# A change to a kernel

A Trainium2 kernel in Tile for eight cores. Each change is traced through the code before it is run; then its result is given, and at the end why.

## The inputs

From the reference program:

~~~python
D_MODEL = 1024
BATCH = 1
SEQ = 256
DEPTH = 1
EPS = 1e-6
PLE_DIM = 256
ATTN_HEADS = 16
HEAD_DIM = 64
ATTN_WIDTH = ATTN_HEADS * HEAD_DIM
MOBA_BLOCK = 256
MOBA_TOPK = 3
Q_CHUNK = 32
SSM_INNER = 2 * D_MODEL
SSM_HEADDIM = 64
SSM_HEADS = SSM_INNER // SSM_HEADDIM
SSM_GROUPS = 4
SSM_STATE = 128
SSM_CONV = 4
SSM_CHUNK = 128
CONV_DIM = SSM_INNER + 2 * SSM_GROUPS * SSM_STATE
DT_MIN = 0.001
DT_MAX = 0.1
D_FF = -(-8 * D_MODEL // (3 * 256)) * 256
IN_SPLITS = (ATTN_WIDTH, ATTN_WIDTH, ATTN_WIDTH, SSM_INNER, CONV_DIM, SSM_HEADS, D_MODEL, D_MODEL)
IN_DIM = sum(IN_SPLITS)
IN_OFFSETS = tuple(np.cumsum(IN_SPLITS)[:-1].tolist())
kernel_name = "hybrid_moba_mamba2_gated_block"
_drawn_inputs = setup_float32
def setup_float32(seed: int = 0) -> dict:
    key = jax.random.key(0)
    ks = jax.random.split(key, 24)
    f32 = jnp.float32
    def normal(k, shape, scale):
        return jax.random.normal(k, shape, f32) * scale
    def gain(k, shape):
        return 1.0 + 0.02 * jax.random.normal(k, shape, f32)
    dt0 = jnp.exp(jax.random.uniform(ks[9], (DEPTH, SSM_HEADS), f32, math.log(DT_MIN), math.log(DT_MAX)))
    return {
        "x": normal(ks[0], (BATCH, SEQ, D_MODEL), 1.0),
        "p": normal(ks[1], (DEPTH, BATCH, SEQ, PLE_DIM), 1.0),
        "ln1_g": gain(ks[2], (DEPTH, D_MODEL)),
        "w_in": normal(ks[3], (DEPTH, D_MODEL, IN_DIM), D_MODEL ** -0.5),
        "q_norm_g": gain(ks[4], (DEPTH, HEAD_DIM)),
        "k_norm_g": gain(ks[5], (DEPTH, HEAD_DIM)),
        "w_o_attn": normal(ks[6], (DEPTH, ATTN_WIDTH, D_MODEL), ATTN_WIDTH ** -0.5),
        "conv_w": normal(ks[7], (DEPTH, SSM_CONV, CONV_DIM), SSM_CONV ** -0.5),
        "conv_b": normal(ks[8], (DEPTH, CONV_DIM), 0.02),
        "dt_bias": dt0 + jnp.log(-jnp.expm1(-dt0)),
        "a_log": jnp.log(jax.random.uniform(ks[10], (DEPTH, SSM_HEADS), f32, 1.0, 16.0)),
        "d_skip": gain(ks[11], (DEPTH, SSM_HEADS)),
        "ssm_norm_g": gain(ks[12], (DEPTH, SSM_INNER)),
        "w_o_ssm": normal(ks[13], (DEPTH, SSM_INNER, D_MODEL), SSM_INNER ** -0.5),
        "w_out": normal(ks[14], (DEPTH, D_MODEL, D_MODEL), D_MODEL ** -0.5),
        "ln2_g": gain(ks[15], (DEPTH, D_MODEL)),
        "w_gate_up": normal(ks[16], (DEPTH, D_MODEL, 2 * D_FF), D_MODEL ** -0.5),
        "w_down": normal(ks[17], (DEPTH, D_FF, D_MODEL), D_FF ** -0.5),
        "ln3_g": gain(ks[18], (DEPTH, D_MODEL)),
        "w_ple_gate": normal(ks[19], (DEPTH, D_MODEL, D_MODEL), D_MODEL ** -0.5),
        "w_ple_proj": normal(ks[20], (DEPTH, PLE_DIM, D_MODEL), PLE_DIM ** -0.5),
    }
def setup_float32(seed=0):
    import zlib
    import numpy as np
    out = dict(_drawn_inputs(seed))
    spreads = {}
    factors = {'ln1_g': 3.549,
     'q_norm_g': 8.0,
     'k_norm_g': 8.0,
     'conv_b': 4.29,
     'd_skip': 7.98,
     'ssm_norm_g': 6.063,
     'ln2_g': 4.598,
     'ln3_g': 8.0}
    for name, (base, spread) in spreads.items():
        noise = np.random.default_rng([zlib.crc32(name.encode()), seed]).standard_normal(out[name].shape)
        drawn = base * np.exp(spread * noise) if base else spread * noise
        out[name] = __import__('jax').numpy.asarray(drawn.astype(out[name].dtype))
    for name, factor in factors.items():
        out[name] = (out[name] * factor).astype(out[name].dtype)
    return out
def setup_inputs():
    return {k: jnp.asarray(v).astype(jnp.bfloat16) for k, v in setup_float32(0).items()}
~~~

## The kernel

This version passes the check below.

~~~python
import contextlib
import concourse.bass as bass
from concourse import mybir
BF = mybir.dt.bfloat16
FH = mybir.dt.float16
F32 = mybir.dt.float32
AF = mybir.ActivationFunctionType
OP = mybir.AluOpType
AX = mybir.AxisListType
NEG = -1.0e30
EPS = 1e-6
SH = ("core_a", "core_b", "hbm")
def input_shard_spec():
    return {
        "w_o_attn": (None, SH, None),
        "w_o_ssm": (None, SH, None),
        "w_down": (None, SH, None),
        "dt_bias": (None, SH),
        "a_log": (None, SH),
        "d_skip": (None, SH),
        "ssm_norm_g": (None, SH),
    }
def kernel(tc, ins, outs):
    nc = tc.nc
    G = [list(range(8))]
    out = outs[0][0]
    x = ins["x"][0]
    V, S, P, T = nc.vector, nc.scalar, nc.gpsimd, nc.tensor
    D = nc.sync
    pid = D.partition_id()
    with (
        tc.sbuf_pool(name="sb", bufs=1) as pool,
        tc.tile_pool(name="ps", bufs=8, space=bass.MemoryType.PSUM) as pp,
        contextlib.ExitStack() as stk,
    ):
        def sb(shape, dt, name):
            return pool.tile(shape, dt, name=name)
        nps = [0]
        def psum(shape, dt=F32):
            nps[0] += 1
            return pp.tile(shape, dt, name=f"p{nps[0]}", tag="b")
        def bc(ap, axis, n):
            a = ap.unsqueeze(axis)
            shp = list(a.shape)
            shp[axis] = n
            return a.to_broadcast(shp)
        def table(name):
            return S.preload_act_table_set(name)
        def after(later, earlier, kind=mybir.DependencyClass.NoSync):
            li = getattr(later, "ins", later)
            ei = getattr(earlier, "ins", earlier)
            tc.add_manual_dep(li, ei.name, mybir.DependencyInfo(kind, mybir.DependencyReason.DATA), reason="order")
        table("natural_log_exp_and_others")
        xt = sb([128, 2, 1024], BF, "xt")
        xv = x.rearrange("(c p) d -> p c d", p=128)
        for c in range(2):
            S.dma_start(out=xt[:, c, :], in_=xv[:, c, :])
        stg = sb([8, 128], BF, "stg")
        S.dma_start(out=stg[:], in_=ins["ln1_g"][0].rearrange("(a c) -> a c", c=128))
        wi = ins["w_in"][0].rearrange("(k p) n -> p k n", p=128)
        def loadw(name, off, n):
            t = sb([128, 8, n], BF, name)
            D.dma_start(out=t[:], in_=wi[:, :, bass.ds(off, n)])
            return t
        wdt = loadw("wdt", pid * 4 + 8192, 4)
        wx = loadw("wx", pid * 256 + 5120, 256)
        grp = pid // 2
        cst = sb([4, 4, 128], BF, "cst")
        cw = ins["conv_w"][0]
        D.dma_start(out=cst[:, 0:2, :].rearrange("k i c -> k (i c)"), in_=cw[:, bass.ds(pid * 256, 256)])
        D.dma_start(out=cst[:, 2:4, :], in_=cw[:, 2048:3072].rearrange("k (b c) -> k b c", b=2)[:, :, bass.ds(grp * 128, 128)])
        cbr = sb([1, 4, 128], BF, "cbr")
        cb = ins["conv_b"]
        D.dma_start(out=cbr[:, 0:2, :].rearrange("o a b -> o (a b)"), in_=cb[:, bass.ds(pid * 256, 256)])
        D.dma_start(out=cbr[:, 2:4, :], in_=cb[:, 2048:3072].rearrange("k (b c) -> k b c", b=2)[:, :, bass.ds(grp * 128, 128)])
        wq = loadw("wq", pid * 128, 128)
        wk = loadw("wk", pid * 128 + 1024, 128)
        wB = loadw("wB", grp * 128 + 7168, 128)
        wC = loadw("wC", grp * 128 + 7680, 128)
        wz = loadw("wz", pid * 256 + 3072, 256)
        wv = loadw("wv", pid * 128 + 2048, 128)
        wos = sb([128, 2, 1024], BF, "wos")
        D.dma_start(out=wos[:], in_=ins["w_o_ssm"][0].rearrange("(a p) n -> p a n", p=128))
        wg = loadw("wg", pid * 256 + 8224, 256)
        xrow = sb([32, 1024], BF, "xrow")
        D.dma_start(out=xrow[:], in_=x[bass.ds(pid * 32, 32), :])
        prow = sb([32, 256], BF, "prow")
        D.dma_start(out=prow[:], in_=ins["p"][0, 0][bass.ds(pid * 32, 32), :])
        woa = sb([128, 1024], BF, "woa")
        D.dma_start(out=woa[:], in_=ins["w_o_attn"][0])
        wout = sb([128, 8, 1024], BF, "wout")
        wov = ins["w_out"][0].rearrange("(k p) n -> p k n", p=128)
        for q in range(4):
            D.dma_start(out=wout[:, 2 * q:2 * q + 2, :], in_=wov[:, 2 * q:2 * q + 2, :])
        wgu = sb([128, 8, 2, 352], BF, "wgu")
        guv = ins["w_gate_up"][0].rearrange("(k p) (u n) -> p k u n", p=128, u=2)
        for q, u in ((0, 0), (1, 0), (0, 1)):
            D.dma_start(out=wgu[:, 4 * q:4 * q + 4, u, :], in_=guv[:, 4 * q:4 * q + 4, u, bass.ds(pid * 352, 352)])
        idf = sb([128, 128], F32, "idf")
        P.memset(idf[:], 1.0)
        P.affine_select(out=idf[:], in_=idf[:], compare_op=OP.is_equal, fill=0.0, base=0, pattern=[[-1, 128]], channel_multiplier=1)
        row = sb([1, 16], BF, "row")
        P.dma_start(out=row[:, 0:4], in_=ins["a_log"][:])
        P.dma_start(out=row[:, 4:8], in_=ins["dt_bias"][:])
        stq = sb([2, 128], BF, "stq")
        P.dma_start(out=stq[0:1, :].rearrange("o (j d) -> o j d", j=2), in_=bc(ins["q_norm_g"][:], 1, 2))
        P.dma_start(out=stq[1:2, :].rearrange("o (j d) -> o j d", j=2), in_=bc(ins["k_norm_g"][:], 1, 2))
        trih = sb([128, 128], FH, "trih")
        P.memset(trih[:], 1.0)
        P.affine_select(out=trih[:], in_=trih[:], compare_op=OP.is_ge, fill=0.0, base=0, pattern=[[1, 128]], channel_multiplier=-1)
        truh = sb([128, 128], FH, "truh")
        P.memset(truh[:], 1.0)
        P.affine_select(out=truh[:], in_=truh[:], compare_op=OP.is_gt, fill=0.0, base=0, pattern=[[-1, 128]], channel_multiplier=1)
        msQ = sb([128, 128], BF, "msQ")
        P.memset(msQ[:], 0.0)
        P.affine_select(out=msQ[:], in_=msQ[:], compare_op=OP.is_ge, fill=NEG, base=0, pattern=[[-1, 128]], channel_multiplier=1)
        sel = sb([4, 256], BF, "sel")
        P.memset(sel[:], 1.0)
        P.affine_select(out=sel[:], in_=sel[:], compare_op=OP.is_ge, fill=0.0, base=0, pattern=[[1, 256]], channel_multiplier=-64)
        P.affine_select(out=sel[:], in_=sel[:], compare_op=OP.is_ge, fill=0.0, base=63, pattern=[[-1, 256]], channel_multiplier=64)
        dcol = sb([4, 1], BF, "dcol")
        P.dma_start(out=dcol[:], in_=ins["d_skip"][0].unsqueeze(1))
        stg2 = sb([18, 128], BF, "stg2")
        P.dma_start(out=stg2[16:18, :], in_=ins["ssm_norm_g"][0].rearrange("(a c) -> a c", c=128))
        P.dma_start(out=stg2[0:8, :], in_=ins["ln2_g"][0].rearrange("(a c) -> a c", c=128))
        P.dma_start(out=stg2[8:16, :], in_=ins["ln3_g"][0].rearrange("(a c) -> a c", c=128))
        mhalf = sb([128, 1], F32, "mhalf")
        P.memset(mhalf[:], -0.5)
        ES = mybir.EngineType
        stk.enter_context(tc.manual_schedule(engines={ES.PE, ES.Activation, ES.DVE}))
        ones = sb([128, 512], BF, "ones")
        V.memset(ones[:], 1.0)
        eps = sb([128, 1], F32, "eps")
        V.memset(eps[:], EPS)
        half = sb([1, 256], BF, "half")
        V.memset(half[:], 0.5)
        raw = sb([128, 2, 260], FH, "raw")
        V.memset(raw[:, :, 0:3], 0.0)
        blk = sb([128, 128], BF, "blk")
        V.memset(blk[:], 0.0)
        V.memset(blk[0:64, 0:64], 1.0)
        V.memset(blk[64:128, 64:128], 1.0)
        def warm(n):
            pw = psum([128, 512])
            for _ in range(n):
                T.matmul(pw[:], lhsT=ones[:, 0:128], rhs=ones[:], start=True, stop=True)
        def rsqrt(dst, src, n):
            S.activation(dst, src, AF.Ln, scale=1.0 / n, bias=eps[0:dst.shape[0], :])
            S.activation(dst, dst, AF.Exp, scale=-0.5)
        warm(9)
        junk = sb([128, 2, 1024], BF, "junk")
        ssx = [sb([128, 2], F32, f"ssx{c}") for c in range(2)]
        rsx = [sb([128, 1], F32, f"rsx{c}") for c in range(2)]
        def sumsq(c):
            n = 576 if c == 0 else 384
            S.activation(junk[:, c, 0:n], xt[:, c, 0:n], AF.Square, accum_out=ssx[c][:, 0:1])
            V.scalar_tensor_tensor(junk[:, c, n:1024], xt[:, c, n:1024], 1.0, xt[:, c, n:1024], op0=OP.mult, op1=OP.mult, accum_out=ssx[c][:, 1:2])
        def rstd(c):
            V.tensor_tensor(rsx[c][:], ssx[c][:, 0:1], ssx[c][:, 1:2], op=OP.add)
            rsqrt(rsx[c][:], rsx[c][:], 1024)
        idb = sb([128, 128], BF, "idb")
        idh = sb([128, 128], FH, "idh")
        V.tensor_copy(idb[:], idf[:])
        V.tensor_copy(idh[:], idf[:])
        sumsq(0)
        rstd(0)
        prm = sb([128, 8], F32, "prm")
        sumsq(1)
        hT = sb([128, 8, 256], FH, "hT")
        dgr = [sb([128, 128], FH, f"dgr{c}") for c in range(2)]
        pts = []
        def xpose(c):
            for lo, hi in ((0, 4), (4, 5), (5, 8)):
                pt = psum([128, hi - lo, 128])
                pts.append(pt)
                for a in range(lo, hi):
                    T.matmul(pt[:, a - lo, :], lhsT=xt[:, c, 128 * a:128 * a + 128], rhs=dgr[c][:], start=True, stop=True)
        def hmul(c):
            t = slice(128 * c, 128 * c + 128)
            V.tensor_tensor(hT[:, 0:4, t], pts[3 * c][:], bc(prm[:, 0:4], 2, 128), op=OP.mult)
            V.tensor_scalar(hT[:, 4, t], pts[3 * c + 1][:, 0, :], prm[:, 4:5], None, op0=OP.mult)
            for a in range(5, 8):
                S.activation(hT[:, a, t], pts[3 * c + 2][:, a - 5, :], AF.Copy, scale=prm[:, a:a + 1])
        V.tensor_scalar(dgr[0][:], idh[:], rsx[0][:], None, op0=OP.mult)
        xpose(0)
        pst = psum([128, 8], BF)
        T.transpose(pst[:], stg[:], idb[0:8, 0:8])
        rstd(1)
        V.tensor_copy(prm[:], pst[:])
        S.activation(dgr[1][:], idh[:], AF.Copy, scale=rsx[1][:])
        hmul(0)
        xpose(1)
        hmul(1)
        warm(1)
        def projT(dst, w, c0, n=128):
            for k in range(8):
                T.matmul(dst, lhsT=w[:, k, c0:c0 + n], rhs=hT[:, k, :], start=(k == 0), stop=(k == 7))
        pcw = psum([128, 26], BF)
        for i in range(4):
            T.transpose(pcw[:, 4 * i:4 * i + 4], cst[:, i, :], idb[0:4, 0:4])
        T.transpose(pcw[:, 16:18], stq[:], idb[0:2, 0:2])
        for i in range(4):
            T.transpose(pcw[:, 18 + 2 * i:19 + 2 * i], cbr[:, i, :], idb[0:1, 0:1])
        pdt = psum([128, 16])
        T.matmul(pdt[:, 8:16], lhsT=ones[0:1, 0:128], rhs=row[:, 0:8], start=True, stop=True)
        for c in range(2):
            for k in range(8):
                T.matmul(pdt[:, 4 * c:4 * c + 4], lhsT=hT[:, k, 128 * c:128 * c + 128], rhs=wdt[:, k, :], start=(k == 0), stop=False)
            T.matmul(pdt[:, 4 * c:4 * c + 4], lhsT=ones[0:1, 0:128], rhs=row[:, 4:8], start=False, stop=True)
        cwh = sb([128, 26], F32, "cwh")
        V.tensor_scalar(cwh[:, 0:16], pcw[:, 0:16], 0.5, None, op0=OP.mult)
        for i in range(18, 26, 2):
            V.tensor_scalar(cwh[:, i:i + 1], pcw[:, i:i + 1], 0.5, None, op0=OP.mult)
        gq = sb([128, 2], F32, "gq")
        V.tensor_scalar(gq[:, 0:1], pcw[:, 16:17], 0.125, None, op0=OP.mult)
        V.tensor_copy(gq[:, 1:2], pcw[:, 17:18])
        dgt = sb([128, 8, 128], FH, "dgt")
        def dtap(i, e):
            if e is V:
                V.tensor_scalar(dgt[:, i, :], idh[:], cwh[:, 8 + i:9 + i], None, op0=OP.mult)
            else:
                S.activation(dgt[:, i, :], idh[:], AF.Copy, scale=cwh[:, 8 + i:9 + i])
        dtap(0, S)
        dtap(1, S)
        dtap(2, V)
        dtr = sb([128, 16], F32, "dtr")
        V.tensor_copy(dtr[:], pdt[:])
        dtn = sb([128, 8], F32, "dtn")
        V.scalar_tensor_tensor(dtn[:], dtr[:, 0:8], -1.0, dtr[:, 0:8], op0=OP.mult, op1=OP.min)
        eA = sb([128, 4], F32, "eA")
        S.activation(eA[:], dtr[:, 8:12], AF.Exp)
        S.activation(dtn[:], dtn[:], AF.Exp)
        S.activation(dtn[:], dtn[:], AF.Ln, bias=1.0)
        for i in range(3, 8):
            dtap(i, V)
        dts = sb([128, 8], F32, "dts")
        V.scalar_tensor_tensor(dts[:], dtr[:, 0:8], 0.0, dtn[:], op0=OP.max, op1=OP.add)
        av = sb([128, 8], F32, "av")
        V.scalar_tensor_tensor(av[:].rearrange("p (c h) -> p c h", c=2), dts[:].rearrange("p (c h) -> p c h", c=2), -1.0, bc(eA[:], 1, 2), op0=OP.mult, op1=OP.mult)
        V.tensor_scalar(av[:], av[:], -60000.0, None, op0=OP.max)
        ah = sb([128, 8], FH, "ah")
        V.tensor_copy(ah[:], av[:])
        dA = sb([128, 8, 128], FH, "dA")
        for i in range(3, 8):
            P.tensor_scalar(dA[:, i, :], truh[:], av[:, i:i + 1], None, op0=OP.mult)
        def dA_act(i):
            S.activation(dA[:, i, :], truh[:], AF.Copy, scale=av[:, i:i + 1])
        u = [sb([128, 2, 256], F32, f"u{i}") for i in range(2)]
        pcv = []
        def tap0(i):
            S.activation(u[i // 2][:, i % 2, :], pcv[i][:], AF.Identity, scale=cwh[:, 4 * i + 3:4 * i + 4], bias=cwh[:, 18 + 2 * i:19 + 2 * i])
        def taps(i):
            for k in (2, 1, 0):
                d = 3 - k
                o = u[i // 2][:, i % 2, d:256]
                V.scalar_tensor_tensor(o, pcv[i][:, 0:256 - d], cwh[:, 4 * i + k:4 * i + k + 1], o, op0=OP.mult, op1=OP.add)
        for c0 in (0, 128):
            pcv.append(psum([128, 256]))
            projT(pcv[-1][:], wx, c0)
        tap0(0)
        dA_act(0)
        dA_act(1)
        tap0(1)
        dA_act(2)
        pqk = psum([128, 2, 256])
        projT(pqk[:, 0, :], wq, 0)
        projT(pqk[:, 1, :], wk, 0)
        sqk = sb([128, 2, 256], BF, "sqk")
        S.activation(sqk[:], pqk[:], AF.Square)
        pcv.append(psum([128, 256]))
        projT(pcv[2][:], wB, 0)
        pms = psum([128, 2, 256])
        T.matmul(pms[:], lhsT=blk[:], rhs=sqk[:], start=True, stop=True)
        rqk = sb([128, 2, 256], F32, "rqk")
        rsqrt(rqk[:], pms[:], 64)
        table("exp_and_others")
        pcv.append(psum([128, 256]))
        projT(pcv[3][:], wC, 0)
        taps(0)
        taps(1)
        for i in range(2):
            V.tensor_copy(raw[:, i, 3:259], pcv[2 + i][:])
        qk = sb([128, 2, 256], FH, "qk")
        for i in range(2):
            V.scalar_tensor_tensor(qk[:, i, :], pqk[:, i, :], gq[:, i:i + 1], rqk[:, i, :], op0=OP.mult, op1=OP.mult)
        dec = sb([128, 2, 4, 128], BF, "dec")
        pR = []
        def decay(c):
            pR.append(psum([128, 4, 128]))
            for h in range(4):
                T.matmul(pR[c][:, h, :], lhsT=dA[:, 4 * c + h, :], rhs=trih[:], start=True, stop=True)
            S.activation(dec[:, c, :, :], pR[c][:], AF.Exp)
        xc = sb([128, 4, 256], BF, "xc")
        ths = [sb([128, 2, 256], F32, f"th{i}") for i in range(2)]
        def tanh(src, sc, i):
            S.activation(ths[i][:], src, AF.Tanh, scale=sc)
        def glu(src, dst, i):
            V.scalar_tensor_tensor(dst, ths[i][:], 1.0, src, op0=OP.add, op1=OP.mult)
        tanh(u[0][:], 1.0, 0)
        pu = psum([128, 2, 256])
        for i in range(2):
            T.matmul(pu[:, i, :], lhsT=cbr[0:1, 2 + i, :], rhs=half[:], start=(i == 0), stop=False, skip_group_check=True)
            for k in range(4):
                T.matmul(pu[:, i, :], lhsT=dgt[:, 4 * i + k, :], rhs=raw[:, i, k:k + 256], start=False, stop=(k == 3), skip_group_check=True)
        pac = psum([128, 4])
        T.matmul(pac[:], lhsT=truh[:], rhs=ah[:, 0:4], start=True, stop=True)
        pE = psum([128, 276])
        for h in range(4):
            o = 64 * (h % 2)
            T.matmul(pE[o:o + 64, 128 * (h // 2):128 * (h // 2) + 128], lhsT=ah[:, 4 + h:5 + h].to_broadcast([128, 64]), rhs=trih[:], start=True, stop=True)
        for j in range(2):
            T.matmul(pE[:, 256 + j:257 + j], lhsT=sel[:, 128 * j:128 * j + 128], rhs=dcol[:], start=True, stop=True)
        T.matmul(pE[:, 258:276], lhsT=stg2[:], rhs=idb[0:18, 0:18], start=True, stop=True)
        tanh(pu[:], 1.0, 1)
        decay(0)
        pE = psum([128, 280])
        T.matmul(pE[:, 276:280], lhsT=truh[:], rhs=ah[:, 0:4], start=True, stop=True)
        for h in range(4):
            o = 64 * (h % 2)
            T.matmul(pE[o:o + 64, 128 * (h // 2):128 * (h // 2) + 128], lhsT=ah[:, 4 + h:5 + h].to_broadcast([128, 64]), rhs=trih[:], start=True, stop=True)
        for j in range(2):
            T.matmul(pE[:, 256 + j:257 + j], lhsT=sel[:, 128 * j:128 * j + 128], rhs=dcol[:], start=True, stop=True)
        T.matmul(pE[:, 258:276], lhsT=stg2[:], rhs=idb[0:18, 0:18], start=True, stop=True)
        decay(1)
        small = sb([128, 20], F32, "small")
        V.tensor_copy(small[:], pE[:, 256:276])
        dsk, prm2 = small[:, 0:2], small[:, 2:20]
        dtw = sb([128, 4], F32, "dtw")
        S.activation(dtw[:], pE[:, 276:280], AF.Exp)
        glu(u[0][:], xc[:, 0:2, :], 0)
        glu(pu[:], xc[:, 2:4, :], 1)
        V.tensor_tensor(dtw[:], dtw[:], dts[:, 0:4], op=OP.mult)
        dgd = sb([128, 2, 128], BF, "dgd")
        for j in range(2):
            P.tensor_scalar(dgd[:, j, :], idf[:], dsk[:, j:j + 1], None, op0=OP.mult)
        wosg = sb([128, 2, 1024], BF, "wosg")
        pS = [None, None]
        pm = [sb([128, 2, 256], FH, f"pm{h}") for h in range(2)]
        smx = [sb([128, 2], F32, f"smx{h}") for h in range(2)]
        ssm = [sb([128, 2], F32, f"ssm{h}") for h in range(2)]
        dgs = sb([128, 2, 2, 128], FH, "dgs")
        PT = sb([128, 2, 3, 128], FH, "PT")
        att = sb([128, 256], BF, "att")
        def scores(h):
            o = 64 * h
            pS[h] = psum([128, 384])
            for c in range(2):
                n, b0 = 128 * (c + 1), 128 * c
                T.matmul(pS[h][:, b0:b0 + n], lhsT=qk[o:o + 64, 0, 128 * c:128 * c + 128], rhs=qk[o:o + 64, 1, 0:n], start=True, stop=False, skip_group_check=True)
                T.matmul(pS[h][:, b0 + 128 * c:b0 + n], lhsT=idb[:], rhs=msQ[:], start=False, stop=True, skip_group_check=True)
        def softmax(h):
            for c in range(2):
                n, b0 = 128 * (c + 1), 128 * c
                V.tensor_reduce(smx[h][:, c:c + 1], pS[h][:, b0:b0 + n], axis=AX.X, op=OP.max, negate=True)
                S.activation(pm[h][:, c, 0:n], pS[h][:, b0:b0 + n], AF.Exp, bias=smx[h][:, c:c + 1], accum_out=ssm[h][:, c:c + 1])
        def diags(h):
            V.reciprocal(ssm[h][:], ssm[h][:])
            for c in range(2):
                V.tensor_scalar(dgs[:, h, c, :], idh[:], ssm[h][:, c:c + 1], None, op0=OP.mult)
        def probs(h):
            p = psum([128, 3, 128])
            for n, (c, kc) in enumerate(((0, 0), (1, 0), (1, 1))):
                T.matmul(p[:, n, :], lhsT=pm[h][:, c, 128 * kc:128 * kc + 128], rhs=dgs[:, h, c, :], start=True, stop=True)
            S.copy(PT[:, h, :, :], p[:])
        for h in range(2):
            scores(h)
        pxt = psum([128, 2, 256], BF)
        for c in range(2):
            for i in range(2):
                T.transpose(pxt[:, c, 128 * i:128 * i + 128], xc[:, i, 128 * c:128 * c + 128], idb[:])
        pcb = psum([128, 3, 128])
        BT, CT = xc[:, 2, :], xc[:, 3, :]
        for n, (s0, l0) in enumerate(((0, 0), (1, 1), (0, 1))):
            T.matmul(pcb[:, n, :], lhsT=BT[:, 128 * s0:128 * s0 + 128], rhs=CT[:, 128 * l0:128 * l0 + 128], start=True, stop=True)
        pz = psum([128, 2, 256])
        projT(pz[:, 0, :], wz, 0)
        projT(pz[:, 1, :], wz, 128)
        cbs = sb([128, 3, 128], BF, "cbs")
        V.tensor_tensor(cbs[:, 0:2, :], pcb[:, 0:2, :], bc(trih[:], 1, 2), op=OP.mult)
        S.copy(cbs[:, 2, :], pcb[:, 2, :])
        gm = sb([128, 2, 4, 128], BF, "gm")
        for e, c, h0, h1 in ((V, 0, 0, 4), (P, 1, 2, 4), (V, 1, 0, 2)):
            e.tensor_tensor(gm[:, c, h0:h1, :], dec[:, c, h0:h1, :], bc(cbs[:, c, :], 1, h1 - h0), op=OP.mult)
        xdt = sb([128, 2, 4, 64], BF, "xdt")
        V.tensor_tensor(xdt[:].rearrange("p c h d -> p (c h) d"), pxt[:].rearrange("p c (h d) -> p (c h) d", d=64), bc(dts[:], 2, 64), op=OP.mult)
        xdw = sb([128, 4, 64], BF, "xdw")
        V.tensor_tensor(xdw[:], pxt[:, 0, :].rearrange("p (h d) -> p h d", d=64), bc(dtw[:], 2, 64), op=OP.mult)
        softmax(0)
        E1 = sb([128, 2, 128], F32, "E1")
        S.activation(E1[:].rearrange("p a b -> p (a b)"), pE[:, 0:256], AF.Exp)
        tanh(pz[:], 0.5, 0)
        table("natural_log_exp_and_others")
        sz = u[0]
        softmax(1)
        glu(pz[:], sz[:], 0)
        P.tensor_scalar(wosg[:, 1, 512:1024], wos[:, 1, 512:1024], prm2[:, 17:18], None, op0=OP.mult)
        pyo = psum([128, 2, 128])
        pyd = psum([128, 2, 256])
        for j in range(2):
            T.matmul(pyd[:, j, :], lhsT=dgd[:, j, :], rhs=xc[:, j, :], start=(j == 0), stop=False, skip_group_check=True)
        for c in range(2):
            for h in range(4):
                o = 64 * (h % 2)
                T.matmul(pyd[o:o + 64, h // 2, 128 * c:128 * c + 128], lhsT=xdt[:, c, h, :], rhs=gm[:, c, h, :], start=False, stop=True, skip_group_check=True)
        for j in range(2):
            T.matmul(pyo[:, j, :], lhsT=xdw[:, 2 * j:2 * j + 2, :], rhs=cbs[:, 2, :], start=True, stop=True)
        pvv = psum([128, 2, 128])
        for c in range(2):
            for k in range(8):
                T.matmul(pvv[:, c, :], lhsT=hT[:, k, 128 * c:128 * c + 128], rhs=wv[:, k, :], start=(k == 0), stop=(k == 7))
        S.activation(wosg[:, 1, 0:512], wos[:, 1, 0:512], AF.Copy, scale=prm2[:, 17:18])
        yz = sb([128, 2, 256], BF, "yz")
        V.scalar_tensor_tensor(yz[:, :, 0:128], pyd[:, :, 0:128], 0.5, sz[:, :, 0:128], op0=OP.mult, op1=OP.mult)
        y1 = sb([128, 2, 128], F32, "y1")
        V.tensor_tensor(y1[:], pyo[:], E1[:], op=OP.mult)
        V.tensor_tensor(y1[:], y1[:], pyd[:, :, 128:256], op=OP.add)
        V.scalar_tensor_tensor(yz[:, :, 128:256], y1[:], 0.5, sz[:, :, 128:256], op0=OP.mult, op1=OP.mult)
        V.tensor_scalar(wosg[:, 0, :], wos[:, 0, :], prm2[:, 16:17], None, op0=OP.mult)
        vt = sb([128, 2, 128], BF, "vt")
        S.copy(vt[:], pvv[:])
        sg = sb([128, 8, 2, 32], FH, "sg")
        rg = sb([128, 8, 2, 32], FH, "rg")
        gc = sb([128, 2, 256], F32, "gc")
        def exchange(dst, src, **kw):
            with tc.collective(replica_groups=G, shared_outs=[dst], sems=1) as cc:
                inc = cc.remote_dma_broadcast_einops(dst, src, remote_sem=cc.sems[0], **kw)
                trig = cc.last_trigger
                cc.wait_inc(cc.sems[0], inc, acquire=[dst])
            return trig
        sqy = sb([128, 2, 256], BF, "sqy")
        P.tensor_tensor(sqy[:], yz[:], yz[:], op=OP.mult)
        def rowproj(dst, mm, vs, after_b=None):
            for b in range(4):
                po = [psum([128, 2, 256])] if b < 3 else [psum([128, 1, 256]) for _ in range(2)]
                for q in range(2):
                    mm(po[q] if b == 3 else po[0], 0 if b == 3 else q, 2 * b + q)
                for i, t in enumerate(po):
                    w = 2 // len(po)
                    a = 2 * b + i * w
                    (V.tensor_copy if (b, i) in vs else S.copy)(dst[:, :, a:a + w, :].rearrange("p s a t -> p a s t"), t[:].rearrange("p a (s t) -> p a s t", t=32))
                if b == 2 and after_b:
                    after_b()
        sB = sb([128, 8, 9, 32], BF, "sB")
        rB = sb([128, 8, 9, 32], BF, "rB")
        sa = sb([128, 8, 8, 32], BF, "sa")
        ra = sb([128, 8, 8, 32], BF, "ra")
        def mm_b(po, q, a):
            for j in range(2):
                T.matmul(po[:, q, :], lhsT=wosg[:, j, 128 * a:128 * a + 128], rhs=yz[:, j, :], start=(j == 0), stop=(j == 1))
        def mm_a(po, q, a):
            T.matmul(po[:, q, :], lhsT=woa[:, 128 * a:128 * a + 128], rhs=att[:], start=True, stop=True)
        def put_ss():
            pss = psum([128, 256])
            for j in range(2):
                T.matmul(pss[:], lhsT=ones[:, 0:128], rhs=sqy[:, j, :], start=(j == 0), stop=(j == 1))
            V.tensor_copy(sB[:, :, 8, :], pss[:].rearrange("p (s t) -> p s t", t=32))
        flat = "p r a t -> p r (a t)"
        with tc.collective(replica_groups=G, shared_outs=[rB[:], ra[:], rg[:]], sems=3) as cc:
            rowproj(sB, mm_b, ((0, 0), (3, 0)), put_ss)
            incB = cc.remote_dma_broadcast_einops(rB[:].rearrange(flat), sB[:].rearrange(flat), remote_sem=cc.sems[0], rearrange="R p S f -> S p R f")
            for h in range(2):
                diags(h)
                probs(h)
            pg = [psum([128, 256]) for _ in range(2)]
            projT(pg[0][:], wg, 0)
            pat = psum([128, 256])
            for h in range(2):
                o = 64 * h
                T.matmul(pat[o:o + 64, :], lhsT=vt[:, 0, o:o + 64], rhs=PT[:, h, 0:2, :], start=True, stop=False, skip_group_check=True)
                T.matmul(pat[o:o + 64, 128:256], lhsT=vt[:, 1, o:o + 64], rhs=PT[:, h, 2, :], start=False, stop=True, skip_group_check=True)
            S.copy(att[:], pat[:])
            projT(pg[1][:], wg, 128)
            for i in range(2):
                V.tensor_scalar(gc[:, i, :], pg[i][:], -80.0, None, op0=OP.max)
            rowproj(sa, mm_a, ((0, 0), (3, 0), (3, 1)))
            inca = cc.remote_dma_broadcast_einops(ra[:].rearrange(flat), sa[:].rearrange(flat), remote_sem=cc.sems[1], rearrange="R p S f -> S p R f")
            S.activation(gc[:], gc[:], AF.Exp, scale=-1.0)
            S.activation(gc[:], gc[:], AF.Ln, bias=1.0)
            cc.wait_inc(cc.sems[0], incB, acquire=[rB[:]])
            rsg = sb([128, 4, 32], F32, "rsg")
            rbp = rB[:, :, 8, :].rearrange("p (g e) t -> p g e t", e=2)
            V.tensor_tensor(rsg[:], rbp[:, :, 0, :], rbp[:, :, 1, :], op=OP.add)
            S.activation(rsg[:], rsg[:], AF.Ln, scale=1.0 / 512, bias=eps[:])
            rsb = sb([128, 4, 32], BF, "rsb")
            S.activation(rsb[:], rsg[:], AF.Exp, scale=-0.5)
            S.activation(sg[:].rearrange("p s i t -> p i s t"), gc[:].rearrange("p i (s t) -> p i s t", t=32), AF.Exp, scale=-1.0)
            incg = cc.remote_dma_broadcast_einops(rg[:].rearrange(flat), sg[:].rearrange(flat), remote_sem=cc.sems[2], rearrange="R p S f -> S p R f")
            trB = cc.last_trigger
            cc.wait_inc(cc.sems[1], inca, acquire=[ra[:]])
            cc.wait_inc(cc.sems[2], incg, acquire=[rg[:]])
        pxr = psum([128, 8, 32], BF)
        for a in range(8):
            T.transpose(pxr[:, a, :], xrow[:, 128 * a:128 * a + 128], idb[0:32, 0:32])
        x0 = sb([128, 8, 32], F32, "x0")
        V.tensor_copy(x0[:], pxr[:])
        ppr = psum([128, 2, 32], BF)
        for a in range(2):
            T.transpose(ppr[:, a, :], prow[:, 128 * a:128 * a + 128], idb[0:32, 0:32])
        pT = sb([128, 2, 32], BF, "pT")
        V.tensor_copy(pT[:], ppr[:])
        def late(t, dst, src, tr):
            i = D.dma_start(out=dst, in_=src)
            after(i, tr, mybir.DependencyClass.Sync)
        wpg = sb([128, 8, 1024], BF, "wpg")
        wpv = ins["w_ple_gate"][0].rearrange("(k p) n -> p k n", p=128)
        late(wgu, wgu[:, 4:8, 1, :], guv[:, 4:8, 1, bass.ds(pid * 352, 352)], trB)
        wd = sb([128, 3, 1024], BF, "wd")
        dv = ins["w_down"][0]
        late(wd, wd[:, 0:2, :], dv[0:256, :].rearrange("(a p) n -> p a n", p=128), trB)
        late(wd, wd[0:96, 2, :], dv[256:352, :], trB)
        warm(10)
        rn = sb([128, 8, 8, 32], BF, "rn")
        pyb = psum([128, 256])
        for r in range(0, 8, 2):
            V.tensor_tensor(rn[:, r:r + 2, :, :], rB[:, r:r + 2, 0:8, :], rsb[:, r // 2, :].unsqueeze(1).unsqueeze(1).to_broadcast([128, 2, 8, 32]), op=OP.mult)
            for q in range(2):
                T.matmul(pyb[:], lhsT=idb[:], rhs=rn[:, r + q, :, :], start=(r + q == 0), stop=(r + q == 7))
        pya = psum([128, 256])
        for r in range(8):
            T.matmul(pya[:], lhsT=idb[:], rhs=ra[:, r, :, :], start=(r == 0), stop=(r == 7))
        m2 = sb([128, 8, 32], F32, "m2")
        V.tensor_tensor(m2[:].rearrange("p (r i) t -> p r (i t)", i=2), pyb[:].rearrange("p (r f) -> p r f", f=64), rg[:, 4:8, :, :].rearrange("p r i t -> p r (i t)"), op=OP.mult)
        m1 = sb([128, 8, 32], F32, "m1")
        mT = sb([128, 8, 32], BF, "mT")
        for q in range(2):
            h4 = slice(4 * q, 4 * q + 4)
            V.tensor_tensor(m1[:, h4, :].rearrange("p (r i) t -> p r (i t)", i=2), pya[:].rearrange("p (r f) -> p r f", f=64)[:, 2 * q:2 * q + 2, :], rg[:, 2 * q:2 * q + 2, :, :].rearrange("p r i t -> p r (i t)"), op=OP.mult)
            V.tensor_tensor(mT[:, h4, :], m1[:, h4, :], m2[:, h4, :], op=OP.add)
        px1 = psum([128, 8, 32])
        for k in range(8):
            for a in range(8):
                T.matmul(px1[:, a, :], lhsT=wout[:, k, 128 * a:128 * a + 128], rhs=mT[:, k, :], start=(k == 0 and a == 0), stop=(k == 7), skip_group_check=True)
        x1b = sb([128, 8, 32], BF, "x1b")
        V.tensor_tensor(x1b[:], px1[:], x0[:], op=OP.add)
        x1 = sb([128, 8, 32], F32, "x1")
        V.tensor_tensor(x1[:], px1[:], x0[:], op=OP.add)
        xa = sb([128, 8, 8, 32], BF, "xa")
        ra1 = sb([128, 8, 32], F32, "ra1")
        with tc.collective(replica_groups=G, shared_outs=[xa[:], ra1[:]], sems=2) as cc:
            incx = cc.remote_dma_broadcast_einops(xa[:].rearrange(flat), x1b[:].rearrange("p a t -> p (a t)"), remote_sem=cc.sems[0], repeat="R p f -> S p R f")
            sq1 = sb([128, 8, 32], BF, "sq1")
            S.activation(sq1[:], x1[:], AF.Square)
            warm(3)
            ps1 = psum([128, 32])
            for a in range(8):
                T.matmul(ps1[:], lhsT=ones[:, 0:128], rhs=sq1[:, a, :], start=(a == 0), stop=(a == 7))
            r1 = sb([128, 32], F32, "r1")
            rsqrt(r1[:], ps1[:], 1024)
            table("exp_and_others")
            incr = cc.remote_dma_broadcast_einops(ra1[:], r1[:], remote_sem=cc.sems[1], repeat="R p f -> S p R f")
            trH = cc.last_trigger
            cc.wait_inc(cc.sems[0], incx, acquire=[xa[:]])
            cc.wait_inc(cc.sems[1], incr, acquire=[ra1[:]])
        for q in range(4):
            late(wpg, wpg[:, 2 * q:2 * q + 2, :], wpv[:, 2 * q:2 * q + 2, :], trH)
        wpp = sb([128, 2, 1024], BF, "wpp")
        late(wpp, wpp[:], ins["w_ple_proj"][0].rearrange("(k p) n -> p k n", p=128), trH)
        for k in range(8):
            V.tensor_scalar(wgu[:, k, :, :], wgu[:, k, :, :], prm2[:, k:k + 1], None, op0=OP.mult)
        warm(6)
        hid = sb([128, 3, 256], BF, "hid")
        R = ra1[:].rearrange("p r t -> p (r t)")
        def plefold(k):
            V.tensor_scalar(wpg[:, k, :], wpg[:, k, :], prm2[:, 8 + k:9 + k], None, op0=OP.mult)
        for j in range(3):
            n = 128 if j < 2 else 96
            pgu = []
            for u in range(2):
                pgu.append(psum([128, 256]))
                for k in range(8):
                    T.matmul(pgu[u][0:n, :], lhsT=wgu[:, k, u, 128 * j:128 * j + n], rhs=xa[:, :, k, :], start=(k == 0), stop=(k == 7))
            gr = sb([128, 256], F32, f"gr{j}")
            V.tensor_tensor(gr[0:n, :], pgu[0][0:n, :], R[0:n, :], op=OP.mult)
            tg = sb([128, 256], F32, f"tg{j}")
            S.activation(tg[0:n, :], gr[0:n, :], AF.Tanh, scale=0.5)
            V.scalar_tensor_tensor(gr[0:n, :], tg[0:n, :], 1.0, gr[0:n, :], op0=OP.add, op1=OP.mult)
            ur = sb([128, 256], F32, f"ur{j}")
            V.tensor_tensor(ur[0:n, :], pgu[1][0:n, :], R[0:n, :], op=OP.mult)
            V.scalar_tensor_tensor(hid[0:n, j, :], gr[0:n, :], 0.5, ur[0:n, :], op0=OP.mult, op1=OP.mult)
        sD = sb([128, 8, 8, 32], BF, "sD")
        rD = sb([128, 8, 8, 32], BF, "rD")
        pod = [psum([128, 2, 256]) for _ in range(3)] + [psum([128, 1, 256]) for _ in range(2)]
        for js in ((0, 1), (2,)):
            for a in range(8):
                t = pod[a // 2] if a < 6 else pod[a - 3]
                q = a % 2 if a < 6 else 0
                for j in js:
                    n = 128 if j < 2 else 96
                    T.matmul(t[:, q, :], lhsT=wd[0:n, j, 128 * a:128 * a + 128], rhs=hid[0:n, j, :], start=(j == 0 and q == 0), stop=(j == 2), skip_group_check=True)
                if js[0] == 2 and (a % 2 == 1 or a == 6):
                    lo, w = (a - 1, 2) if a < 6 else (a, 1)
                    (V.tensor_copy if a in (1, 6, 7) else S.copy)(sD[:, :, lo:lo + w, :].rearrange("p s a t -> p a s t"), t[:].rearrange("p a (s t) -> p a s t", t=32))
        exchange(rD[:].rearrange(flat), sD[:].rearrange(flat), rearrange="R p S f -> S p R f")
        for k in range(8):
            plefold(k)
        ppj = psum([128, 256])
        for k in range(2):
            for j in range(4):
                T.matmul(ppj[32 * j:32 * j + 32, :], lhsT=pT[:, k, :], rhs=wpp[:, k, 256 * j:256 * j + 256], start=(k == 0), stop=(k == 1), tile_position=(0, 32 * j))
        pj2 = sb([128, 256], F32, "pj2")
        V.tensor_scalar(pj2[:], ppj[:], 0.5, None, op0=OP.mult)
        warm(8)
        pdn = psum([128, 256])
        for r in range(8):
            T.matmul(pdn[:], lhsT=idb[:], rhs=rD[:, r, :, :], start=(r == 0), stop=(r == 7))
        x2b = sb([128, 8, 32], BF, "x2b")
        V.tensor_tensor(x2b[:].rearrange("p a t -> p (a t)"), x1[:].rearrange("p a t -> p (a t)"), pdn[:], op=OP.add)
        sq2 = sb([128, 8, 32], BF, "sq2")
        S.activation(sq2[:], x2b[:], AF.Square)
        pgt = psum([128, 256])
        def gate(ks):
            for k in ks:
                for j in range(4):
                    T.matmul(pgt[32 * j:32 * j + 32, :], lhsT=x2b[:, k, :], rhs=wpg[:, k, 256 * j:256 * j + 256], start=(k == 0), stop=(k == 7), tile_position=(0, 32 * j))
        gate(range(0, 3))
        ps2 = psum([128, 1])
        for k in range(8):
            for j in range(4):
                T.matmul(ps2[32 * j:32 * j + 32, :], lhsT=sq2[:, k, :], rhs=ones[:, 0:1], start=(k == 0), stop=(k == 7), tile_position=(0, 32 * j))
        r2 = sb([128, 1], F32, "r2")
        V.tensor_scalar(r2[:], ps2[:], 4.0 / 1024, 4.0 * EPS, op0=OP.mult, op1=OP.add)
        P.tensor_tensor(r2[:], r2[:], mhalf[:, 0:1], op=OP.pow)
        gate(range(3, 8))
        pxt2 = psum([128, 256])
        for a in range(8):
            j, q = a // 2, a % 2
            T.matmul(pxt2[32 * j:32 * j + 32, 128 * q:128 * q + 128], lhsT=x2b[:, a, :], rhs=idb[:], start=True, stop=True, tile_position=(0, 32 * j))
        tg3 = sb([128, 256], F32, "tg3")
        S.activation(tg3[:], pgt[:], AF.Tanh, scale=r2[:, 0:1])
        V.scalar_tensor_tensor(tg3[:], tg3[:], 1.0, pj2[:], op0=OP.add, op1=OP.mult)
        fo = sb([128, 256], BF, "fo")
        V.tensor_tensor(fo[:], tg3[:], pxt2[:], op=OP.add)
        fa = [xa[:].rearrange(flat), rn[:].rearrange(flat)]
        hp = [slice(64 * i, 64 * i + 64) for i in range(2)]
        with tc.collective(replica_groups=G, shared_outs=[fa[i][hp[i], :, :] for i in range(2)], sems=2) as cc:
            inc = [cc.remote_dma_broadcast_einops(fa[i][hp[i], :, :], fo[hp[i], :], remote_sem=cc.sems[i], repeat="R p f -> S p R f") for i in range(2)]
            for i in range(2):
                cc.wait_inc(cc.sems[i], inc[i], acquire=[fa[i][hp[i], :, :]])
        ov = out.rearrange("(r t) (j c) -> j t r c", t=32, c=256)
        for j in range(4):
            (D if j % 2 == 0 else S).dma_start(out=ov[j], in_=fa[j // 2][32 * j:32 * j + 32, :, :])
~~~

## The check

Each version is built for the chip and then run in the instruction-level simulator with its race detector on. The run must end, and the outputs must be finite and agree with the reference within bounds. A version can fail by a data race, a semaphore race, a deadlock, NaN or inf, wrong values, a read of memory that it has not written, or a refusal by the build. The simulator fills memory that was never written with NaN and refuses most reads of bytes that still belong to an earlier tile. Tile gives a tile its slot at its first write; tiles of one tag take their slots in the order in which the code first writes them, while other ready work may be reordered; a deadlock over slots is found when the kernel is built.

## Change 1, to the kernel above

~~~diff
--- before.py
+++ after.py
@@ -312,28 +312,6 @@
             T.matmul(pE[:, 256 + j:257 + j], lhsT=sel[:, 128 * j:128 * j + 128], rhs=dcol[:], start=True, stop=True)
         T.matmul(pE[:, 258:276], lhsT=stg2[:], rhs=idb[0:18, 0:18], start=True, stop=True)
         tanh(pu[:], 1.0, 1)
-        decay(0)
-        pE = psum([128, 280])
-        T.matmul(pE[:, 276:280], lhsT=truh[:], rhs=ah[:, 0:4], start=True, stop=True)
-        for h in range(4):
-            o = 64 * (h % 2)
-            T.matmul(pE[o:o + 64, 128 * (h // 2):128 * (h // 2) + 128], lhsT=ah[:, 4 + h:5 + h].to_broadcast([128, 64]), rhs=trih[:], start=True, stop=True)
-        for j in range(2):
-            T.matmul(pE[:, 256 + j:257 + j], lhsT=sel[:, 128 * j:128 * j + 128], rhs=dcol[:], start=True, stop=True)
-        T.matmul(pE[:, 258:276], lhsT=stg2[:], rhs=idb[0:18, 0:18], start=True, stop=True)
-        decay(1)
-        small = sb([128, 20], F32, "small")
-        V.tensor_copy(small[:], pE[:, 256:276])
-        dsk, prm2 = small[:, 0:2], small[:, 2:20]
-        dtw = sb([128, 4], F32, "dtw")
-        S.activation(dtw[:], pE[:, 276:280], AF.Exp)
-        glu(u[0][:], xc[:, 0:2, :], 0)
-        glu(pu[:], xc[:, 2:4, :], 1)
-        V.tensor_tensor(dtw[:], dtw[:], dts[:, 0:4], op=OP.mult)
-        dgd = sb([128, 2, 128], BF, "dgd")
-        for j in range(2):
-            P.tensor_scalar(dgd[:, j, :], idf[:], dsk[:, j:j + 1], None, op0=OP.mult)
-        wosg = sb([128, 2, 1024], BF, "wosg")
         pS = [None, None]
         pm = [sb([128, 2, 256], FH, f"pm{h}") for h in range(2)]
         smx = [sb([128, 2], F32, f"smx{h}") for h in range(2)]
@@ -348,10 +326,13 @@
                 n, b0 = 128 * (c + 1), 128 * c
                 T.matmul(pS[h][:, b0:b0 + n], lhsT=qk[o:o + 64, 0, 128 * c:128 * c + 128], rhs=qk[o:o + 64, 1, 0:n], start=True, stop=False, skip_group_check=True)
                 T.matmul(pS[h][:, b0 + 128 * c:b0 + n], lhsT=idb[:], rhs=msQ[:], start=False, stop=True, skip_group_check=True)
-        def softmax(h):
+        def rowmax(h):
             for c in range(2):
                 n, b0 = 128 * (c + 1), 128 * c
                 V.tensor_reduce(smx[h][:, c:c + 1], pS[h][:, b0:b0 + n], axis=AX.X, op=OP.max, negate=True)
+        def rowexp(h):
+            for c in range(2):
+                n, b0 = 128 * (c + 1), 128 * c
                 S.activation(pm[h][:, c, 0:n], pS[h][:, b0:b0 + n], AF.Exp, bias=smx[h][:, c:c + 1], accum_out=ssm[h][:, c:c + 1])
         def diags(h):
             V.reciprocal(ssm[h][:], ssm[h][:])
@@ -364,6 +345,28 @@
             S.copy(PT[:, h, :, :], p[:])
         for h in range(2):
             scores(h)
+        decay(0)
+        pE = psum([128, 280])
+        T.matmul(pE[:, 276:280], lhsT=truh[:], rhs=ah[:, 0:4], start=True, stop=True)
+        for h in range(4):
+            o = 64 * (h % 2)
+            T.matmul(pE[o:o + 64, 128 * (h // 2):128 * (h // 2) + 128], lhsT=ah[:, 4 + h:5 + h].to_broadcast([128, 64]), rhs=trih[:], start=True, stop=True)
+        for j in range(2):
+            T.matmul(pE[:, 256 + j:257 + j], lhsT=sel[:, 128 * j:128 * j + 128], rhs=dcol[:], start=True, stop=True)
+        T.matmul(pE[:, 258:276], lhsT=stg2[:], rhs=idb[0:18, 0:18], start=True, stop=True)
+        decay(1)
+        dtw = sb([128, 4], F32, "dtw")
+        S.activation(dtw[:], pE[:, 276:280], AF.Exp)
+        glu(u[0][:], xc[:, 0:2, :], 0)
+        glu(pu[:], xc[:, 2:4, :], 1)
+        small = sb([128, 20], F32, "small")
+        V.tensor_copy(small[:], pE[:, 256:276])
+        dsk, prm2 = small[:, 0:2], small[:, 2:20]
+        V.tensor_tensor(dtw[:], dtw[:], dts[:, 0:4], op=OP.mult)
+        dgd = sb([128, 2, 128], BF, "dgd")
+        for j in range(2):
+            P.tensor_scalar(dgd[:, j, :], idf[:], dsk[:, j:j + 1], None, op0=OP.mult)
+        wosg = sb([128, 2, 1024], BF, "wosg")
         pxt = psum([128, 2, 256], BF)
         for c in range(2):
             for i in range(2):
@@ -381,17 +384,20 @@
         gm = sb([128, 2, 4, 128], BF, "gm")
         for e, c, h0, h1 in ((V, 0, 0, 4), (P, 1, 2, 4), (V, 1, 0, 2)):
             e.tensor_tensor(gm[:, c, h0:h1, :], dec[:, c, h0:h1, :], bc(cbs[:, c, :], 1, h1 - h0), op=OP.mult)
+        rowmax(0)
         xdt = sb([128, 2, 4, 64], BF, "xdt")
         V.tensor_tensor(xdt[:].rearrange("p c h d -> p (c h) d"), pxt[:].rearrange("p c (h d) -> p (c h) d", d=64), bc(dts[:], 2, 64), op=OP.mult)
         xdw = sb([128, 4, 64], BF, "xdw")
         V.tensor_tensor(xdw[:], pxt[:, 0, :].rearrange("p (h d) -> p h d", d=64), bc(dtw[:], 2, 64), op=OP.mult)
-        softmax(0)
         E1 = sb([128, 2, 128], F32, "E1")
         S.activation(E1[:].rearrange("p a b -> p (a b)"), pE[:, 0:256], AF.Exp)
+        rowexp(0)
         tanh(pz[:], 0.5, 0)
+        rowexp(1)
         table("natural_log_exp_and_others")
+        rowmax(1)
+        diags(0)
         sz = u[0]
-        softmax(1)
         glu(pz[:], sz[:], 0)
         P.tensor_scalar(wosg[:, 1, 512:1024], wos[:, 1, 512:1024], prm2[:, 17:18], None, op0=OP.mult)
         pyo = psum([128, 2, 128])
@@ -408,14 +414,18 @@
         for c in range(2):
             for k in range(8):
                 T.matmul(pvv[:, c, :], lhsT=hT[:, k, 128 * c:128 * c + 128], rhs=wv[:, k, :], start=(k == 0), stop=(k == 7))
+        probs(0)
+        pg = [psum([128, 256])]
+        projT(pg[0][:], wg, 0)
         S.activation(wosg[:, 1, 0:512], wos[:, 1, 0:512], AF.Copy, scale=prm2[:, 17:18])
+        V.tensor_scalar(wosg[:, 0, :], wos[:, 0, :], prm2[:, 16:17], None, op0=OP.mult)
         yz = sb([128, 2, 256], BF, "yz")
         V.scalar_tensor_tensor(yz[:, :, 0:128], pyd[:, :, 0:128], 0.5, sz[:, :, 0:128], op0=OP.mult, op1=OP.mult)
         y1 = sb([128, 2, 128], F32, "y1")
         V.tensor_tensor(y1[:], pyo[:], E1[:], op=OP.mult)
         V.tensor_tensor(y1[:], y1[:], pyd[:, :, 128:256], op=OP.add)
         V.scalar_tensor_tensor(yz[:, :, 128:256], y1[:], 0.5, sz[:, :, 128:256], op0=OP.mult, op1=OP.mult)
-        V.tensor_scalar(wosg[:, 0, :], wos[:, 0, :], prm2[:, 16:17], None, op0=OP.mult)
+        diags(1)
         vt = sb([128, 2, 128], BF, "vt")
         S.copy(vt[:], pvv[:])
         sg = sb([128, 8, 2, 32], FH, "sg")
@@ -450,6 +460,7 @@
         def mm_a(po, q, a):
             T.matmul(po[:, q, :], lhsT=woa[:, 128 * a:128 * a + 128], rhs=att[:], start=True, stop=True)
         def put_ss():
+            probs(1)
             pss = psum([128, 256])
             for j in range(2):
                 T.matmul(pss[:], lhsT=ones[:, 0:128], rhs=sqy[:, j, :], start=(j == 0), stop=(j == 1))
@@ -458,17 +469,13 @@
         with tc.collective(replica_groups=G, shared_outs=[rB[:], ra[:], rg[:]], sems=3) as cc:
             rowproj(sB, mm_b, ((0, 0), (3, 0)), put_ss)
             incB = cc.remote_dma_broadcast_einops(rB[:].rearrange(flat), sB[:].rearrange(flat), remote_sem=cc.sems[0], rearrange="R p S f -> S p R f")
-            for h in range(2):
-                diags(h)
-                probs(h)
-            pg = [psum([128, 256]) for _ in range(2)]
-            projT(pg[0][:], wg, 0)
             pat = psum([128, 256])
             for h in range(2):
                 o = 64 * h
                 T.matmul(pat[o:o + 64, :], lhsT=vt[:, 0, o:o + 64], rhs=PT[:, h, 0:2, :], start=True, stop=False, skip_group_check=True)
                 T.matmul(pat[o:o + 64, 128:256], lhsT=vt[:, 1, o:o + 64], rhs=PT[:, h, 2, :], start=False, stop=True, skip_group_check=True)
             S.copy(att[:], pat[:])
+            pg.append(psum([128, 256]))
             projT(pg[1][:], wg, 128)
             for i in range(2):
                 V.tensor_scalar(gc[:, i, :], pg[i][:], -80.0, None, op0=OP.max)
~~~

### Trace

1. The diff in order.
 - Hunk 1 removes the block from `decay(0)` to `wosg = sb(...)` that stood after `tanh(pu[:], 1.0, 1)`.
 - Hunk 2 splits `softmax(h)` into `rowmax(h)` (DVE writes `smx[h]`) and `rowexp(h)` (ACT reads `smx[h]`, writes `pm[h]` and `ssm[h]`).
 - Hunk 3 puts the removed block back after the two `scores(h)` calls. `small`, `dsk` and `prm2` now follow the two `glu` calls. PSUM tag "b" therefore sees `pS[0]`, `pS[1]`, `pR[0]`, `pE`, `pR[1]`.
 - Hunk 4 adds `rowmax(0)` before `xdt`, then `rowexp(0)`, `rowexp(1)`, `rowmax(1)` and `diags(0)` around the second table load, and drops both `softmax` calls.
 - Hunk 5 adds `probs(0)` and the first `pg` tile with its projection after `pvv`, moves the fold of `wosg[:, 0, :]` ahead of `yz`, and adds `diags(1)`.
 - Hunk 6 calls `probs(1)` inside `put_ss`.
 - Hunk 7 removes the diags/probs loop and the two-tile `pg` list, and appends the second `pg` tile after `att`.

2. Hunks 1 and 3: does any moved name lose its writer? `dsk` and `prm2` are bound after `V.tensor_copy(small[:], pE[:, 256:276])`. Their first uses are `dgd` a few lines later and the `wosg` folds after that. `dtw` is written by `S.activation(dtw[:], pE[:, 276:280], AF.Exp)` before the multiply by `dts`. The `pE` in use is the 280-column tile, rebound before all of these. `xc` is written by the `glu` calls, now after `scores`, and its first readers are the transposes into `pxt`, later still. `qk` was written before either position. The names close on these lines.

3. Do the PSUM slots hold for that order? At `decay(0)` the tiles in use are `pu` (held until `glu(pu[:], ...)`), `pac` and the first `pE` (no readers, released after their matmuls), `pS[0]` and `pS[1]`. With `pR[0]` that is six, and with the second `pE` seven. `pR[1]` makes eight at worst. `pqk` and `pcv` had their last reads on DVE earlier, in the `qk` and `raw` copies, and no PE instruction behind them is needed for those reads. At `pz` the live set is at most `pS[0]`, `pS[1]`, `pR[0]`, `pR[1]`, `pE`, `pxt`, `pcb` and `pz`, which is eight. `pR[0]` and `pR[1]` are released by the `dec` activations, which wait only on earlier matmuls. No cycle appears.

4. Hunk 4, DVE and ACT streams. `stk.enter_context(tc.manual_schedule(engines={ES.PE, ES.Activation, ES.DVE}))` puts these three engines under a manual schedule, read here as the written order. The ACT order is E1's Exp, `rowexp(0)`, `tanh(pz[:], 0.5, 0)`, `rowexp(1)`, `table(...)`. The DVE order is `rowmax(0)`, `xdt`, `xdw`, `rowmax(1)`, `diags(0)`, `glu(pz...)`.

5. Head 0: who writes `smx[0]` before `rowexp(0)` reads it? `rowmax(0)` runs `V.tensor_reduce(smx[h][:, c:c + 1], ..., negate=True)` for c=0 over columns 0:128 and for c=1 over columns 128:384. Both come earlier in the text, so the dependency tracked is write then read, and a semaphore is produced. Head 0 is sound.

6. Head 1: who writes `smx[1]` before `rowexp(1)` reads it? For c=0 the read is `bias=smx[h][:, c:c + 1]`, that is `smx[1][:, 0:1]`, and for c=1 it is `smx[1][:, 1:2]`. The only writer in the whole kernel is `V.tensor_reduce(smx[h]...)` inside `rowmax(1)`. That call is written after `rowexp(1)` and after the table load. The tile comes from `smx = [sb([128, 2], F32, f"smx{h}") for h in range(2)]`, with no memset and no DMA.

7. Could tracking turn the pair round? Dependencies follow the access history in the order traced. At the trace of `rowexp(1)` the history of `smx[1]` has no write, so no read-after-write wait is produced. `rowmax(1)` then gains a write-after-read dependency on `rowexp(1)`, which pins the reduce behind the read. The order is therefore certain, and it is not a race. Each of the 128 partitions reads 8 bytes of `smx[1]` that nothing has written, and the simulator's fill there is NaN.

8. How far would the value go? An ACTIVATE computes func(scale*in + bias), and the Trainium skill's ScalarE page adds that a NaN at the affine result gives NaN for exp. `pm[1]` and `ssm[1]` would be NaN, then `dgs`, `PT`, `att`, `sa` and the output. So NaN is the consequence if the unwritten read itself is let through. The read of unwritten bytes comes first.

9. `ssm[1]` and `diags(1)`: `diags(1)` is written after `rowexp(1)`, so its own inputs are ordered, though poisoned. `rowmax(1)` still reads `pS[1]`, which holds that tile a little longer, until the reduce.

10. Hunks 5 and 6: are slots free for `probs(0)` and `pg[0]`? Live at that point are at most `pz`, `pyo`, `pyd`, `pvv`, `pS[1]`, the probs tile and `pg[0]`, which is seven. `pE` ends at E1 and `pxt` at `xdw`. `probs(0)` needs `dgs` from `diags(0)`, which needs only ACT work already issued. In `rowproj`, `pg[0]` stays live while `po`, the probs tile and `pss` come and go; the copies of b=0 to b=2 precede `after_b()`. At b=3 two tiles are added, and the total stays within eight.

11. Hunk 7: `pg.append(psum([128, 256]))` precedes `projT(pg[1][:], wg, 128)`, and the `gc` loop reads both tiles afterwards. `PT[:, 1]` is written by `probs(1)` in `put_ss`, which `rowproj(sB, ...)` runs before `pat`. Operand shapes and memories are unchanged, and GpSimd gains no PSUM operand.

12. Weighing. The slots, the moved block and the late `pg` tile hold. One fault stands on every schedule: `rowexp(1)` takes its bias from `smx[1]` before `rowmax(1)` first writes it. The forecast is a read of never-written memory, with NaN in `pm[1]` as the nearest alternative label if such a read is only seen through its values.

Verdict before the run: it reads memory that it has not written, or goes out of bounds (chance of passing: 3 in 100).

### Result

The version read memory that it had not written, or went out of bounds.

~~~text
concourse.bass_interp.WorkerFailure: Worker process crashed during simulation: 1 (exit code 1), 2 (exit code 1), 3 (exit code 1), 4 (exit code 1), 5 (exit code 1), 6 (exit code 1), 7 (exit code 1), 8 (exit code 1)
Worker 1 raised RuntimeError: Attempt to read data for sbuf tensor smx1_445 (id: 72) accessed memory that's uninitialized
(The other workers' errors are in this exception's `raised`, and on stderr.)
~~~

## Trying a fix

Step 6 already found this fault. The message's smx1_445 is smx[1], an SBUF tile, refused when rowexp(1) takes its bias; all eight workers, 1 to 8, failed. The misplaced line is rowmax(1), which has to be written before rowexp(1).

~~~diff
--- before.py
+++ after.py
@@ -394,7 +394,7 @@
         rowexp(0)
         tanh(pz[:], 0.5, 0)
+        rowmax(1)
         rowexp(1)
         table("natural_log_exp_and_others")
-        rowmax(1)
         diags(0)
         sz = u[0]
~~~

Both columns of smx[1] are now written before rowexp(1) reads them, and the dependency becomes a read after a write. The DVE order stays xdw, rowmax(1), diags(0); only ACT gains a wait, on a reduce that needs pS[1] and earlier DVE work. No later PE instruction feeds it, so no cycle appears. At most eight PSUM tiles are live, none added. The remaining risk is a slot or race fault in the moved blocks that this stop hid. Chance of passing: 91 in 100.

The patched version passed the check.

The pass confirms that the written order of reduce and exponent was the fault, and that the moved blocks hid no second one that the check reports; the patched version was not run on a chip. The patch cures it: one line moves, DVE keeps its order, and the rest of the change stays. ACT's `rowexp(1)` and the `table(...)` call behind it now wait for the reduce. Moving `rowexp(1)` below `rowmax(1)` is another place to mend, not run.

## Why change 1 failed

A read takes its wait from the writes traced before it; a write traced later is held behind the read and cannot supply it. The rule comes from the code's order and the simulator's refusal. Before the change, `softmax(h)` held reduce and exponent in one loop body, in that order.

By the code, a chip would take whatever bytes lay in the tile as bias: a NaN or an extreme value would spoil head 1 (not run).

The trace in hindsight. Step 6 decided it, and step 7 shows that the order is fixed rather than raced; the result bears both out. Step 8 left open whether the unwritten read would be let through and surface as NaN; the result settles that the read is refused.

One label in step 1 is false: the table load of hunk 4 is the third `table(...)` call in the kernel, not the second; nothing rests on it. Step 3 misplaces two reads: `pcv[0]` and `pcv[1]` are last read in `taps(0)` and `taps(1)`, not in the `raw` copies. Those reads are also on DVE and come ahead of the copies, so what step 3 draws from them stands. The 8 bytes per partition in step 7 recount as two fp32 columns. The failing version reached simulation, so its build found no deadlock over the slots counted in steps 3 and 10; the patched version has the same order of PSUM tiles, and its pass bears out steps 2 and 11 as well.

To carry over. When a helper that writes and then reads a tile is split in two, check for each call index that the writing half is traced before the reading half, and look for any other writer of that tile.
